# A change to a kernel

A Trainium2 kernel in Tile. Each change is traced through the code before it is run; then its result is given, and at the end why.

## The inputs

From the reference program:

~~~python
D_MODEL = 1024
BATCH = 1
SEQ = 1024
DEPTH = 2
N_MEM = 256
X_HEADS = 4
X_HEAD_DIM = 128
X_WIDTH = X_HEADS * X_HEAD_DIM
MLA_HEADS = 12
QK_NOPE = 128
QK_ROPE = 64
V_HEAD = 128
Q_LORA = 384
KV_LORA = 256
ROPE_THETA = 10000.0
MIX_WIDTH = MLA_HEADS * V_HEAD
INNER = MIX_WIDTH + X_WIDTH
RWKV_HEAD = 64
RWKV_HEADS = MIX_WIDTH // RWKV_HEAD
DECAY_LORA = 64
ICLR_LORA = 64
GN_EPS = 64e-5
NORM_EPS = 1e-6
Q_BLOCK = 128
N_MIXERS = 2
N_MLA = (DEPTH + 1) // 2
N_RWKV = DEPTH // 2
MLA_IN = Q_LORA + KV_LORA + QK_ROPE + X_WIDTH + INNER
RWKV_SHIFT = 3 * MIX_WIDTH + DECAY_LORA + ICLR_LORA
RWKV_IN = RWKV_SHIFT + X_WIDTH + INNER
kernel_name = 'hybrid_mla_rwkv7_memxattn_gated'
_first_inputs = setup_inputs
_narrow_inputs = setup_inputs
~~~

The reference program's inputs, by name, type and shape:

~~~text
x: float32 [1, 1024, 1024]
mem: float32 [1, 256, 1024]
positions: int32 [1, 1024]
norm_g: float32 [2, 1024]
mem_norm_g: float32 [2, 1024]
w_mem_kv: float32 [2, 1024, 1024]
w_in_mla: float32 [1, 1024, 3264]
mla_q_norm_g: float32 [1, 384]
mla_kv_norm_g: float32 [1, 256]
mla_w_uq: float32 [1, 384, 2304]
mla_w_ukv: float32 [1, 256, 3072]
w_in_rwkv: float32 [1, 1024, 7296]
rwkv_mu: float32 [1, 4736]
rwkv_w0: float32 [1, 1536]
rwkv_w2: float32 [1, 64, 1536]
rwkv_a0: float32 [1, 1536]
rwkv_a2: float32 [1, 64, 1536]
rwkv_k_k: float32 [1, 1536]
rwkv_k_a: float32 [1, 1536]
rwkv_r_k: float32 [1, 1536]
rwkv_gn_w: float32 [1, 1536]
rwkv_gn_b: float32 [1, 1536]
w_out: float32 [2, 2048, 1024]
final_g: float32 [1024]
~~~

## The kernel

This version passes the check below. Parts that the changes do not touch are left out, as marked.

~~~python
from contextlib import ExitStack
import numpy as np
import concourse.bass as bass
from concourse import mybir
F32 = mybir.dt.float32
F32R = mybir.dt.float32r
BF16 = mybir.dt.bfloat16
I32 = mybir.dt.int32
AF = mybir.ActivationFunctionType
ALU = mybir.AluOpType
AX = mybir.AxisListType
PSUM = bass.MemoryType.PSUM
DRAM = bass.MemoryType.DRAM
P = 128
T = 512
S = 1024
D = 1024
NH = 12
C0 = float(np.exp(-0.5))
ATT_SCALE = float(192.0 ** -0.5)
MEM_SCALE = float(128.0 ** -0.5)
NEG = -1.0e30
TWO_PI = 6.283185307179586
HALF_PI = 1.5707963267948966
# ... lines 25 to 32 stand in the diff
def interleave(*gens):
    live = [[0, n, g] for g, n in gens]
    while live:
        it = min(live, key=lambda x: (x[0] + 1) / x[1])
        it[0] += 1
        if next(it[2], "end") == "end":
            live.remove(it)
class Build:
    def __init__(self, tc, A, st):
        self.tc, self.nc, self.A = tc, tc.nc, A
# ... lines 43 to 52 stand in the diff
        dt = lambda s: self.dram.tile([P, T], F32, tag=s, name=s)
        self.mkd = [[dt(f"mk{l}{i}") for i in range(2)] for l in range(2)]
        self.mvd = [[dt(f"mv{l}{i}") for i in range(2)] for l in range(2)]
        self.carry = [self.dram.tile([P, P], F32, tag=f"cr{p}", name=f"cr{p}") for p in range(NH)]
        self.setup()
    def name(self, s):
        self.n += 1
# ... lines 60 to 73 stand in the diff
        self.b64 = self.cst[:, CB64 : CB64 + P]
        self.col = lambda i: self.cst[:, CCOL + i : CCOL + i + 1]
        self.eps_n = self.col(1)
        self.eps_g = self.col(2)
        self.omu = self.c([P, 37], F32, "omu")
        nc.vector.tensor_scalar(self.omu[:], self.prm[:, PMU : PMU + 37], -1.0, 1.0, ALU.mult, ALU.add)
        self.oka = self.c([P, 12], F32, "oka")
        nc.vector.tensor_scalar(self.oka[:], self.prm[:, PKA : PKA + 12], -1.0, 1.0, ALU.mult, ALU.add)
    def pc(self, i):
        return self.prm[:, i : i + 1]
    def split(self, hi, lo, src):
        self.nc.scalar.copy(hi, src)
        self.nc.vector.tensor_sub(lo, src, hi.bitcast(F32))
    def split_scaled(self, src, scale, s):
        hi, lo = self.g(dt=F32R, s=s + "h"), self.g(dt=F32R, s=s + "l")
        self.nc.scalar.activation(hi[:], src, AF.Copy, scale=scale)
        self.nc.vector.scalar_tensor_tensor(lo[:], src, scale, hi[:].bitcast(F32), ALU.mult, ALU.subtract)
        return hi, lo
    def split_g(self, src, s):
        hi, lo = self.g(dt=F32R, s=s + "h"), self.g(dt=F32R, s=s + "l")
        self.split(hi[:], lo[:], src)
        return hi, lo
    def weights(self, src, cols=1024):
        nc = self.nc
        raw = self.wp.tile([P, 1024], F32, tag="wr", name=self.name("wr"))
        nc.sync.dma_start(raw[:, :cols], src)
        res = []
# ... lines 101 to 110 stand in the diff
        mm(ps, a[0], b[0], start=start, stop=False)
        mm(ps, a[0], b[1], start=False, stop=False)
        mm(ps, a[1], b[0], start=False, stop=stop)
    def mmt(self):
        return self.mmp.tile([P, T], F32, tag="mm", name=self.name("mm"))
    def gemm(self, ps, w, x, K, cw=128):
        per = T // cw
        for k in range(K):
            hi, lo = w[k // per]
            o = (k % per) * cw
            self.mm3(ps, (hi[:, o : o + cw], lo[:, o : o + cw]), x[k], k == 0, k == K - 1)
    def squares(self, acc, x, N=T):
        nc = self.nc
        if acc is None:
            acc = self.g(s="sqa")
            nc.scalar.activation(acc[:, :N], x, AF.Square)
        else:
            sq = self.g(s="sqb")
            nc.scalar.activation(sq[:, :N], x, AF.Square)
            nc.vector.tensor_add(acc[:, :N], acc[:, :N], sq[:, :N])
        return acc
    def rstd(self, acc, width, aux, N=T):
        nc = self.nc
        ps = aux()
        nc.tensor.matmul(ps[:, :N], self.ones, acc[:, :N], start=True, stop=True)
        std = self.g(s="std")
        nc.scalar.activation(std[:, :N], ps[:, :N], AF.Sqrt, bias=self.eps_n, scale=1.0 / width)
        r = self.g(s="rstd")
        nc.vector.reciprocal(r[:, :N], std[:, :N])
        return r
    def normed(self, x, gcol, r, N=T):
# ... lines 142 to 148 stand in the diff
            t = self.g(s="memr")
            nc.sync.dma_start(t[:], A["memT"][:, i * T : (i + 1) * T])
            raw.append(t)
        half = lambda k: raw[k // 2][:, (k % 2) * 256 : (k % 2) * 256 + 256]
        acc = None
        for k in range(8):
            acc = self.squares(acc, half(k), 256)
        r = self.rstd(acc, D, aux, 256)
        ms = []
        for i in range(4):
            t = self.g(s="mn")
            for j in range(2):
                k = 2 * i + j
                nc.vector.scalar_tensor_tensor(
                    t[:, j * 256 : j * 256 + 256], half(k), self.pc(PMG + l * 8 + k), r[:, :256], ALU.mult, ALU.mult
                )
# ... lines 165 to 170 stand in the diff
                mk.append(self.g([P, 2, 256], s="mk"))
            w = self.weights(A["wmk"][l, h])
            ps = self.mmt()
            self.gemm(ps[:, :256], w, ms, 8)
            nc.scalar.copy(mk[-1][:, h % 2, :], ps[:, :256])
        for cb in range(2):
            ws = self.weights(A["wmv"][l, cb, 0]) + self.weights(A["wmv"][l, cb, 1])
            ps = self.mmt()
            for mb in range(2):
                for k in range(8):
                    hi, lo = ws[k // 2]
                    o = (k % 2) * 256
                    m = tuple(x[:, mb * P : mb * P + P] for x in ms[k])
                    self.mm3(
                        ps[:, mb * 256 : mb * 256 + 256], m, (hi[:, o : o + 256], lo[:, o : o + 256]), k == 0, k == 7
# ... lines 186 to 193 left out
    def softmax(self, segs, out=None):
        nc = self.nc
        sm = self.smp.tile([P, 8], F32, tag="sm", name=self.name("sm"))
        n = len(segs)
        for i, (ps, own, _) in enumerate(segs):
            nc.vector.tensor_reduce(sm[:, i : i + 1], ps[:, :own], AX.X, ALU.max, negate=True)
        if n > 1:
            nc.vector.tensor_tensor(out=sm[:, 0:1], in0=sm[:, 0:1], in1=sm[:, 1:2], op=ALU.min)
        out = out or [self.g(s="p") for _ in segs]
        for i, (p, (ps, own, full)) in enumerate(zip(out, segs)):
            nc.scalar.activation(p[:, :own], ps[:, :own], AF.Exp, bias=sm[:, 0:1], accum_out=sm[:, 2 + i : 3 + i])
            if own < full:
                nc.gpsimd.memset(p[:, own:full], 0.0)
        if n > 1:
            nc.vector.tensor_tensor(out=sm[:, 2:3], in0=sm[:, 2:3], in1=sm[:, 3:4], op=ALU.add)
        nc.vector.reciprocal(sm[:, 4:5], sm[:, 2:3])
        for p, (ps, own, _) in zip(out, segs):
            nc.vector.tensor_scalar_mul(p[:, :own], p[:, :own], sm[:, 4:5])
        return out
    def mem_attn(self, l, h, q, s_tile, pt_tile, o_tile):
        nc = self.nc
        raw = self.g(s="mkr")
        nc.sync.dma_start(raw[:, :256], self.mkd[l][h // 2][:, h % 2 * 256 : h % 2 * 256 + 256])
        src = self.mvd[l][h // 2][:].rearrange("p (b c) -> p b c", b=2)[:, :, h % 2 * P : h % 2 * P + P]
        nc.sync.dma_start(raw[:, 256:].rearrange("p (b c) -> p b c", b=2), src)
        k = self.g(dt=F32R, s="mks")
        self.split(k[:, :256], k[:, 256:], raw[:, :256])
        k = (k[:, :256], k[:, 256:])
        v = self.g([P, 2, 2, P], F32R, s="mvs")
        self.split(v[:, 0], v[:, 1], raw[:, 256:].rearrange("p (b c) -> p b c", b=2))
        pr = []
        for j in range(4):
            ps = s_tile()
            self.mm3(ps[:, :256], (q[0][:, j * P : j * P + P], q[1][:, j * P : j * P + P]), k, True, True)
            if j % 2 == 0:
                p = self.g(s="mp")
            pr.append(p[:, j % 2 * 256 : j % 2 * 256 + 256])
            self.softmax([(ps, 256, 256)], [pr[j]])
        ps_o = o_tile()
        for mb in range(2):
            pt = pt_tile()
            for j in range(4):
                nc.tensor.transpose(pt[:, j * P : j * P + P], pr[j][:, mb * P : mb * P + P], self.ident)
# ... lines 237 to 266 stand in the diff
        with ExitStack() as st:
            pool = lambda name, bufs, **kw: st.enter_context(tc.tile_pool(name=name, bufs=bufs, **kw))
            lp = pool("l0", 1)
            psb = pool("l0b", 3, space=PSUM)
            pst = pool("l0t", 2, space=PSUM)
            pso = pool("l0o", 1, space=PSUM)
            b_tile = lambda: psb.tile([P, T], F32, tag="b", name=self.name("b"))
# ... lines 274 to 293 stand in the diff
                nc.vector.tensor_copy(ang[:], pi[:])
                nc.vector.tensor_scalar_mul(ang[:], ang[:], self.col(0))
                nc.vector.tensor_scalar_mul(n[:], ang[:], 1.0 / TWO_PI)
                ni = self.heap.tile([P, T], I32, tag="g", name=self.name("ni"))
                nc.vector.tensor_copy(ni[:], n[:])
                nc.vector.tensor_copy(n[:], ni[:])
                for rc in (RC1, RC2, RC3):
                    nc.vector.scalar_tensor_tensor(ang[:], n[:], -rc, ang[:], ALU.mult, ALU.add)
                for sg in (1.0, -1.0):
                    nc.vector.tensor_scalar(n[:], ang[:], sg, TWO_PI / 2, ALU.mult, ALU.is_gt)
                    nc.vector.scalar_tensor_tensor(ang[:], n[:], -sg * TWO_PI, ang[:], ALU.mult, ALU.add)
                nc.vector.tensor_scalar(ang[:], ang[:], 3.1415925, -3.1415925, ALU.min, ALU.max)
                sl = slice(hf * T, hf * T + T)
                nc.scalar.activation(sin[:, sl], ang[:], AF.Sin)
# ... lines 308 to 344 stand in the diff
                nc.gpsimd.tensor_mul(sw[:], sw[:], sin[:, sl])
# ... lines 346 to 417 stand in the diff
                    for tb in range(4):
                        ps = self.mmt()
                        for j in range(2):
                            t0 = (tb % 2 * 2 + j) * P
                            for k in range(2):
                                c = ckv[tb // 2][k]
# ... lines 424 to 430 left out
                        hd["v"].append(self.split_g(ps[:], "v"))
                        yield
            def scores(h, gq):
                hd = heads[h]
                hf, nk = gq // 2, (gq + 1) * 256
                mm = nc.tensor.matmul
                res = []
                for j in range(2):
                    q0 = gq % 2 * 256 + j * P
                    own = nk - (1 - j) * P
                    qh, ql = (x[:, q0 : q0 + P] for x in hd["qn"][hf])
                    qs = hd["qr"][hf][:, q0 : q0 + P]
                    segs = []
                    for kh in range((nk + T - 1) // T):
                        k0, n = kh * T, min(T, nk - kh * T)
                        kn = hd["kn"][kh]
                        ps = b_tile()
                        o = ps[:, :n]
                        mm(o, qh, kn[0][:, :n], start=True, stop=False)
                        mm(o, qh, kn[1][:, :n], start=False, stop=False)
                        mm(o, ql, kn[0][:, :n], start=False, stop=False)
                        mm(o, qs, kr[kh][0][:, :n], start=False, stop=False)
                        last = k0 + n == nk
                        mm(o, qs, kr[kh][1][:, :n], start=False, stop=not last)
# ... lines 455 to 461 stand in the diff
                nk = (gq + 1) * 256
                if gq % 2 == 0:
                    hd["gt"], hd["y"] = self.g(s="gt"), self.g(s="y")
                    nc.sync.dma_start(hd["gt"][:], gsp[h][gq // 2][:])
                po = o_tile()
                for kb2 in range(nk // 256):
                    pt = t_tile()
                    for i in range(2):
                        for j in range(2):
                            o, kb = i * 256 + j * P, kb2 * 2 + i
                            src = pr[j][kb // 4][:, kb % 4 * P : kb % 4 * P + P]
                            nc.tensor.transpose(pt[:, o : o + P], src, self.ident)
                    hl = self.split_g(pt[:], "pt")
                    for i in range(2):
                        kb = kb2 * 2 + i
                        v = hd["v"][kb // 2]
                        o = (kb % 2) * 256 + h % 2 * P
                        self.mm3(
                            po[:, :256],
                            (v[0][:, o : o + P], v[1][:, o : o + P]),
                            (hl[0][:, i * 256 : i * 256 + 256], hl[1][:, i * 256 : i * 256 + 256]),
# ... lines 483 to 486 left out
                nc.vector.tensor_mul(hd["y"][:, sl], po[:, :256], hd["gt"][:, sl])
                if gq % 2 == 1:
# ... lines 489 to 500 stand in the diff
            for _ in project(1):
                pass
            att = attend()
            for h in range(NH):
                nxt = project(h + 2) if h + 2 < NH else iter(())
                for i in range(8):
                    next(att)
# ... lines 508 to 514 stand in the diff
            lp = pool("l1", 1)
            ip = pool("l1i", 1)
# ... lines 517 to 520 left out
            a_tile = lambda: psa.tile([P, T], F32, tag="a", name=self.name("a"))
            b_tile = lambda: psb.tile([P, T], F32, tag="b", name=self.name("b"))
            c_tile = lambda: psc.tile([P, T], F32, tag="c", name=self.name("c"))
            y_tile = lambda: psy.tile([P, T], F32, tag="y", name=self.name("y"))
            tl = lambda shape, dt, s: lp.tile(list(shape), dt, tag=s, name=s)
            rmask = tl([P, T], F32, "rmask")
            nc.gpsimd.memset(rmask[:], 1.0)
            nc.gpsimd.memset(rmask[:].rearrange("p (c t) -> p c t", t=64)[:, :, 0:1], 0.0)
            prev = tl([P, 37], F32, "prev")
# ... lines 530 to 535 left out
            self.ysp[1] = [[self.dram.tile([P, T], F32, tag=f"y1_{k}_{hf}", name=f"y1_{k}_{hf}") for hf in range(2)] for k in range(16)]
            am = self.cst[:, CAM : CAM + 256]
            env = dict(rmask=rmask, am=am, ip=ip, a_tile=a_tile, b_tile=b_tile, c_tile=c_tile, y_tile=y_tile)
            xns, twa = [None, None], tl([P, T], F32, "twa")
            items = [dict(AR=ARs[i % 3], XT=XTs[i % 2], U2=U2, p=i % NH, hf=i // NH, twa=twa) for i in range(2 * NH)]
            def proj(i, hf):
                w = self.weights(A["wu1"][i])
                ps = self.mmt()
                self.gemm(ps[:], w, xns[hf], 8)
                return ps
            def shifted(i, hf):
                ps = proj(i, hf)
                t = self.g(s="u")
                nc.scalar.activation(t[:], ps[:], AF.Copy, scale=self.omu[:, i : i + 1])
                mu = self.pc(PMU + i)
                nc.vector.scalar_tensor_tensor(t[:, 1:], ps[:, : T - 1], mu, t[:, 1:], ALU.mult, ALU.add)
                pv = prev[:, i : i + 1]
                nc.vector.scalar_tensor_tensor(t[:, 0:1], pv, mu, t[:, 0:1], ALU.mult, ALU.add)
                if hf == 0:
# ... lines 555 to 565 stand in the diff
                nc.vector.tensor_copy(twa[64:128, :], wa[64:128, :])
            def gate(m, hf):
                ps = proj(41 + m, hf)
                sg = self.g(s="sg")
                nc.scalar.activation(sg[:], ps[:], AF.Silu)
                return sg
            def gated(m, hf, mix, sg):
                nc.vector.tensor_mul(sg[:], mix, sg[:])
                nc.sync.dma_start(self.ysp[1][m][hf][:], sg[:])
            def project(i):
                d = items[i]
                for j, n in enumerate("rkv"):
                    d[n] = shifted(12 * j + d["p"], d["hf"])
                    yield
            def early_gates(*its):
                for i in its:
                    items[i]["sg"] = gate(items[i]["p"], items[i]["hf"])
                    yield
            def scan(i):
                d = items[i]
                if "sg" not in d:
                    d["sg"] = gate(d["p"], d["hf"])
                    yield
                yield from self.scan(d, env)
                gated(d["p"], d["hf"], d["y"][:], d["sg"])
                yield
            def mem_head(h, hf):
                ps = proj(37 + h, hf)
                q = self.split_scaled(ps[:], MEM_SCALE, "qm")
                yield
                sg = gate(12 + h, hf)
                yield
# ... lines 598 to 612 stand in the diff
                if step == NH:
                    begin(1)
                gens = []
                for i, (f, n) in reversed(list(enumerate(stages))):
                    if 0 <= step - i < N:
                        gens.append((f(step - i), n))
# ... lines 619 to 624 stand in the diff
        rmask, am, a_tile = (env[x] for x in ("rmask", "am", "a_tile"))
        nc = self.nc
# ... lines 627 to 633 stand in the diff
        mm(ps[:], w2[0:64, :], twa[0:64, :], start=True, stop=True)
        ACT.activation(sig[:], ps[:], AF.Sigmoid, bias=self.pc(PW0 + p))
        ps = a_tile()
        mm(ps[:], w2[64:128, :], twa[64:128, :], start=True, stop=True)
        ACT.activation(a[:], ps[:], AF.Sigmoid, bias=self.pc(PA0 + p))
        yield
        sq = self.g(s="sq")
        ACT.activation(sq[:], k[:], AF.Square, scale=self.pc(PKK + p))
        ps = a_tile()
# ... lines 643 to 646 left out
        yield
# ... lines 648 to 655 left out
        ps = a_tile()
# ... lines 657 to 677 left out
        SAV, BKT, AM = [], [], []
        for hd in range(2):
# ... lines 680 to 687 left out
        ps = a_tile()
# ... lines 689 to 719 left out
        for b in range(2):
            for i in range(4):
                src = AM[i][32 * b : 32 * b + 32, :, 0:128].rearrange("p c (h t) -> p c h t", h=2)
# ... lines 723 to 725 left out
        for i in range(4):
            src = AM[i][0:32, :, 0:128].rearrange("p c (h t) -> p c h t", h=2)
            ACT.copy(A21[:, 4 * i : 4 * i + 4, :].rearrange("p (c h) t -> p c h t", h=2), src[:, :, :, 32:64])
        d.update(f=f, SAV=SAV, BKT=BKT, AM=AM, bonus=bonus, inv=inv, sysd=sysd)
    def invert(self, d, env):
        XT, U2, inv, sysd = (d[x] for x in ("XT", "U2", "inv", "sysd"))
        A21 = inv[0:32]
        ip, b_tile = env["ip"], env["b_tile"]
        nc = self.nc
        mm = nc.tensor.matmul
# ... lines 736 to 741 left out
        U = ip.tile([P, 32, 8], F32, tag="U", name=self.name("U"))
# ... lines 743 to 745 left out
        for u in range(31, 0, -1):
            if u % 4 == 0:
                yield
            i0 = u // 4
# ... lines 750 to 757 left out
        for ih in range(2):
# ... lines 759 to 762 left out
            for b in range(2):
                src = ps[0:32, :].rearrange("p (i s c) -> p i s c", i=4, c=4)[:, :, b * 16 : b * 16 + 16, :]
# ... lines 765 to 774 left out
        for hd in range(2):
# ... lines 776 to 781 left out
        ps = b_tile()
# ... lines 783 to 795 left out
        ps = b_tile()
        for g4 in range(4):
            mm(ps[0:32, g4 * P : g4 * P + P], M1[:, g4, :], U2[:, g4, :], start=True, stop=True)
        for hd in range(2):
            src = ps[0:32, :].rearrange("p (c h t) -> p c h t", h=2, t=32)
            ACT.copy(XT[hd * 64 : hd * 64 + 32, :, 32:64], src[:, :, hd, :])
    def scan(self, d, env):
        p, hf, AR, XT, f, SAV, BKT, AM, bonus = (d[x] for x in ("p", "hf", "AR", "XT", "f", "SAV", "BKT", "AM", "bonus"))
        c_tile, y_tile = env["c_tile"], env["y_tile"]
        nc = self.nc
        mm = nc.tensor.matmul
# ... lines 807 to 847 left out
        ps = y_tile()
        mm(ps[:], self.b64, yT[:], start=True, stop=True)
        V.tensor_sub(yT[:], yT[:], ps[:])
        ys = self.g(s="ys")
        ACT.activation(ys[:], yT[:], AF.Square)
        ps = y_tile()
        mm(ps[:], self.b64, ys[:], start=True, stop=True)
        ACT.activation(ys[:], ps[:], AF.Sqrt, bias=self.eps_g)
        V.reciprocal(ys[:], ys[:])
        G.tensor_mul(yT[:], yT[:], ys[:])
        V.tensor_scalar(yT[:], yT[:], self.pc(PGW + p), self.pc(PGB + p), ALU.mult, ALU.add)
        G.tensor_add(yT[:], yT[:], bonus[:])
        d["y"] = yT
def trunk(tc, A):
    with ExitStack() as st:
        b = Build(tc, A, st)
        nc = b.nc
        b.layer0()
# ... lines 866 to 881 stand in the diff
    i = np.arange(P)
    c[:, CI : CI + P] = np.eye(P)
    c[:, CONES : CONES + P] = 1.0
    blk = (i[:, None] // 64 == i[None, :] // 64).astype(f)
    c[:, CB : CB + P] = blk
    c[:, CB64 : CB64 + P] = blk / 64
    s, t = i % 64, i % 64
    c[:, CAM : CAM + P] = s[:, None] < t[None, :]
    c[:, CAM + P : CAM + 256] = s[:, None] <= t[None, :]
# ... lines 891 to 894 left out
    c[:, CU : CU + 256] = u.reshape(P, 256)
    c[:, CMASK : CMASK + P] = np.where(i[None, :] > i[:, None], f(NEG), f(0))
    freq = np.power(10000.0, (-np.arange(0, 64, 2, dtype=f) / f(64)).astype(np.float64)).astype(f)
    c[:, CCOL] = np.tile(freq, 4)
# ... lines 899 to 903 left out
def layout(inp):
    a = {k: np.asarray(v) for k, v in inp.items()}
    con = np.ascontiguousarray
    def blocks(w, cw=128):
        K, N = w.shape[0] // P, w.shape[1] // cw
        return con(w.reshape(K, P, N, cw).transpose(2, 1, 0, 3).reshape(N, P, K * cw))
    d = {}
    d["xT"] = con(a["x"][0].T)
    d["memT"] = con(a["mem"][0].T.reshape(8, P, 256).transpose(1, 0, 2).reshape(P, 2048))
    d["pos"] = con(a["positions"].reshape(1, S))
    eo = np.concatenate([np.arange(0, 64, 2), np.arange(1, 64, 2)])
    w = a["w_in_mla"][0]
    cols = np.concatenate([np.arange(640), 640 + eo, 640 + eo, np.arange(704, 3264)])
    d["wu0"] = blocks(w[:, cols])
    w = a["mla_w_uq"][0].reshape(384, NH, 192)
    nope = w[:, :, :128].reshape(384, NH * P)
    rope = w[:, :, 128:][:, :, eo].reshape(384, NH * 64)
    d["wuq"] = blocks(np.concatenate([nope, rope], axis=1))
    w = a["mla_w_ukv"][0].reshape(256, NH, 256)
    d["wkn"] = blocks(w[:, :, :128].reshape(256, NH * P))
    d["wv"] = blocks(w[:, :, 128:].reshape(256, NH * P), 256)
    wm = a["w_mem_kv"]
# ... lines 926 to 932 stand in the diff
            a["mla_kv_norm_g"][0], a["rwkv_mu"][0]]
    vecs += [a["rwkv_" + n][0] for n in ("w0", "a0", "k_k", "k_a", "r_k", "gn_w", "gn_b")]
    d["prm"] = con(np.concatenate([v.reshape(-1, P).T for v in vecs], axis=1))
    d["cst"] = host_constants()
    return d
def kernel(**inputs):
    import concourse.bacc as bacc
    import concourse.tile as tile
    from concourse.bass_utils import run_bass_kernel_spmd
# ... lines 942 to 952 left out
~~~

## The check

Each version is built for the chip and then run in the instruction-level simulator with its race detector on. The run must end, and the outputs must be finite and agree with the reference within bounds. A version can fail by a data race, a semaphore race, a deadlock, NaN or inf, wrong values, a read of memory that it has not written, or a refusal by the build. The simulator fills memory that was never written with NaN and refuses most reads of bytes that still belong to an earlier tile. Tile gives a tile its slot at its first write; tiles of one tag take their slots in the order in which the code first writes them, while other ready work may be reordered; a deadlock over slots is found when the kernel is built. The race detector takes semaphore waits and drains, with what follows from them, as order. Queue order serves between TensorE's matmuls and transposes, except in the row-tile case below; on another engine it does not order a compute instruction's write after an earlier compute instruction's read, whatever the distance. It also counts as data races, when nothing orders them, two engines on one PSUM bank and 32-partition quadrant, reads included; two matmuls from different row tiles of one tiling mode into one bank and quadrant; and two Pool instructions in which different Q7 cores both read or both write the same 16 partitions, the cores being counted from each operand's start partition. A wait on an engine's compute instruction covers its earlier compute instructions. Most reads of SBUF or PSUM bytes last written under another tensor's name are refused, padding included.

## Change 1, to the kernel above

~~~diff
--- before.py
+++ after.py
@@ -25,8 +25,8 @@
 RC1 = 6.28125
 RC2 = float(np.float32(round((TWO_PI - RC1) * 2.0**21) / 2.0**21))
 RC3 = float(np.float32(TWO_PI - RC1 - RC2))
-CI, CONES, CB, CB64, CAM, CU, CMASK, CCOL = 0, 128, 256, 384, 512, 768, 1024, 1152
-NCST = CCOL + 8
+CCOL, CONES, CI, CB, CB64, CAM, CU, CMASK = 0, 8, 136, 264, 392, 520, 776, 1032
+NCST = CMASK + 128
 PNG, PMG, PFG, PQG, PKVG, PMU, PW0 = 0, 16, 32, 40, 43, 45, 82
 PA0, PKK, PKA, PRK, PGW, PGB = PW0 + 12, PW0 + 24, PW0 + 36, PW0 + 48, PW0 + 60, PW0 + 72
 NPRM = PW0 + 84
@@ -43,10 +43,12 @@
         self.n = 0
         pool = lambda name, bufs, **kw: st.enter_context(tc.tile_pool(name=name, bufs=bufs, **kw))
         self.const = pool("const", 1)
-        self.wp = pool("w", 2)
+        self.wp = pool("w", 3)
+        self.w2p = pool("w2", 2)
         self.ws = pool("ws", 4)
         self.smp = pool("sm", 4)
-        self.heap = pool("heap", 65)
+        self.heap = pool("heap", 55)
+        self.heap2 = pool("heap2", 12)
         self.mmp = pool("mmp", 2, space=PSUM)
         self.dram = pool("dram", 1, space=DRAM)
         self.ysp = [None, None]
@@ -60,14 +62,16 @@
         return f"{s}_{self.n}"
     def g(self, shape=(P, T), dt=F32, s="g"):
         return self.heap.tile(list(shape), dt, tag="g", name=self.name(s))
+    def e(self, s, dt=F32):
+        return self.heap2.tile([P, T], dt, tag="e", name=self.name(s))
     def c(self, shape, dt, s):
         return self.const.tile(list(shape), dt, tag=s, name=s)
     def setup(self):
         nc, A = self.nc, self.A
         self.cst = self.c([P, NCST], F32, "cst")
-        nc.sync.dma_start(self.cst[:], A["cst"])
         self.prm = self.c([P, NPRM], F32, "prm")
         nc.sync.dma_start(self.prm[:], A["prm"])
+        nc.sync.dma_start(self.cst[:, :CI], A["cst"][:, :CI])
         self.ident = self.cst[:, CI : CI + P]
         self.ones = self.cst[:, CONES : CONES + P]
         self.bones = self.cst[:, CB : CB + P]
@@ -101,10 +105,11 @@
         for c in range(0, cols, T):
             n = min(T, cols - c)
             hi = self.ws.tile([P, T], F32R, tag="wh", name=self.name("wh"))
-            lo = self.ws.tile([P, T], F32R, tag="wl", name=self.name("wl"))
-            nc.scalar.copy(hi[:, :n], raw[:, c : c + n])
-            nc.gpsimd.tensor_sub(lo[:, :n], raw[:, c : c + n], hi[:, :n].bitcast(F32))
-            res.append((hi, lo))
+            x = raw[:, c : c + n]
+            lo = x.bitcast(F32R)
+            nc.scalar.copy(hi[:, :n], x)
+            nc.gpsimd.tensor_sub(lo, x, hi[:, :n].bitcast(F32))
+            res.append((hi[:], lo))
         return res
     def mm3(self, ps, a, b, start, stop):
         mm = self.nc.tensor.matmul
@@ -142,7 +147,7 @@
         t = self.g(s="nrm")
         self.nc.vector.scalar_tensor_tensor(t[:, :N], x, self.pc(gcol), r[:, :N], ALU.mult, ALU.mult)
         return t
-    def mem_kv(self, l, aux):
+    def mem_norm(self, l, aux):
         nc, A = self.nc, self.A
         raw = []
         for i in range(4):
@@ -165,6 +170,9 @@
             hi, lo = self.split_g(t[:], "m")
             for j in range(2):
                 ms.append((hi[:, j * 256 : j * 256 + 256], lo[:, j * 256 : j * 256 + 256]))
+        return ms
+    def mem_kv(self, l, ms):
+        nc, A = self.nc, self.A
         mk, mv = [], []
         for h in range(4):
             if h % 2 == 0:
@@ -237,30 +245,38 @@
             hl = self.split_g(pt[:], "mpt")
             self.mm3(ps_o[:], (v[:, 0, mb, :], v[:, 1, mb, :]), (hl[0][:], hl[1][:]), mb == 0, mb == 1)
         return ps_o
-    def out_proj(self, l, hf, xin, keep):
+    def out_proj(self, l, hf, xin, fin, groups=(3, 0, 1, 2)):
         nc, A = self.nc, self.A
-        ys = []
-        for k in range(16):
-            t = self.g(s="yr")
-            nc.sync.dma_start(t[:], self.ysp[l][k][hf][:])
-            ys.append(self.split_g(t[:], "y"))
-        acc = None
-        for m in range(8):
-            xr = self.g(s="xr")
-            nc.sync.dma_start(xr[:], xin(m, hf))
-            ws = self.weights(A["wo"][l, m, 0]) + self.weights(A["wo"][l, m, 1])
-            ps = self.mmt()
-            self.gemm(ps[:], ws, [(a[:], b[:]) for a, b in ys], 16)
-            nc.vector.tensor_add(xr[:], ps[:], xr[:])
-            keep(m, xr)
-            acc = self.squares(acc, xr[:])
-        return acc
-    def norm_split(self, load, acc, gcol, aux):
+        xs, acc = [], None
+        for g in groups:
+            ys = []
+            for k in range(4 * g, 4 * g + 4):
+                t, hi = self.e("yr"), self.e("yh", F32R)
+                nc.sync.dma_start(t[:], self.ysp[l][k][hf][:])
+                lo = t[:].bitcast(F32R)
+                self.split(hi[:], lo, t[:])
+                ys.append((hi[:], lo))
+            for m in range(8):
+                if g == groups[0]:
+                    xs.append(self.g(s="xr"))
+                    nc.sync.dma_start(xs[m][:], xin(m, hf))
+                if m % 2 == 0:
+                    ws = self.weights(A["wo"][l, g, m // 2])
+                ps = self.mmt()
+                self.gemm(ps[:], ws[m % 2 : m % 2 + 1], ys, 4)
+                nc.vector.tensor_add(xs[m][:], ps[:], xs[m][:])
+                if g == groups[-1]:
+                    acc = self.squares(acc, xs[m][:])
+                    fin(m, xs[m], acc)
+                yield
+    def norm_split(self, xs, acc, gcol, aux):
         r = self.rstd(acc, D, aux)
         out = []
-        for k in range(8):
-            hi, lo = self.split_g(self.normed(load(k)[:], gcol + k, r)[:], "xn")
-            out.append((hi[:], lo[:]))
+        for k, x in enumerate(xs):
+            self.nc.vector.scalar_tensor_tensor(x[:], x[:], self.pc(gcol + k), r[:], ALU.mult, ALU.mult)
+            hi, lo = self.g(dt=F32R, s="xn"), x[:].bitcast(F32R)
+            self.split(hi[:], lo, x[:])
+            out.append((hi[:], lo))
         return out
     def layer0(self):
         nc, A, tc = self.nc, self.A, self.tc
@@ -274,20 +290,57 @@
             t_tile = lambda: pst.tile([P, T], F32, tag="pt", name=self.name("pt"))
             o_tile = lambda: pso.tile([P, T], F32, tag="po", name=self.name("po"))
             tl = lambda shape, dt, s: lp.tile(list(shape), dt, tag=s, name=s)
-            self.mem_kv(0, b_tile)
-            xn = []
-            for hf in range(2):
-                xs = []
+            xn, rx = [], []
+            def load_x(hf):
+                acc, xs = None, []
+                xn.append(xs)
                 for k in range(8):
                     t = self.g(s="x")
                     nc.sync.dma_start(t[:], A["xT"][k * P : k * P + P, hf * T : hf * T + T])
-                    xs.append(t)
+                    acc = self.squares(acc, t[:])
+                    hi, g = self.g(dt=F32R, s="xh"), self.pc(PNG + k)
+                    nc.scalar.activation(hi[:], t[:], AF.Copy, scale=g)
+                    lo = t[:].bitcast(F32R)
+                    nc.vector.scalar_tensor_tensor(lo, t[:], g, hi[:].bitcast(F32), ALU.mult, ALU.subtract)
+                    xs.append((hi[:], lo))
+                    if k == 7:
+                        rx.append(self.rstd(acc, D, b_tile))
+                    yield
+            def proj(i, hfs=(0, 1)):
+                w = self.weights(A["wu0"][i])
+                res = []
+                for hf in hfs:
+                    ps = self.mmt()
+                    self.gemm(ps[:], w, xn[hf], 8)
+                    t = self.e("u")
+                    nc.vector.tensor_mul(t[:], ps[:], rx[hf][:])
+                    res.append(t)
+                return res
+            raw = [[None] * 6 for _ in range(2)]
+            def low(hf):
+                for i in range(6):
+                    w = self.weights(A["wu0"][i])
+                    ps = self.mmt()
+                    self.gemm(ps[:], w, xn[hf], 8)
+                    t = tl([P, T], F32, f"cl{i}{hf}") if i < 3 else self.g(s="c") if i < 5 else self.e("c")
+                    raw[hf][i] = t
+                    nc.scalar.copy(t[:], ps[:])
+                    nc.vector.tensor_mul(t[:], t[:], rx[hf][:])
+                    yield
+            def lora(i0, n, gcol, hf, alloc):
                 acc = None
-                for t in xs:
+                for t in raw[hf][i0 : i0 + n]:
                     acc = self.squares(acc, t[:])
-                xn.append(self.norm_split(lambda k: xs[k], acc, PNG, b_tile))
+                r = self.rstd(acc, n * P, b_tile)
+                res = []
+                for i, t in enumerate(raw[hf][i0 : i0 + n]):
+                    nc.vector.scalar_tensor_tensor(t[:], t[:], self.pc(gcol + i), r[:], ALU.mult, ALU.mult)
+                    hi, lo = alloc(f"ch{i0 + i}{hf}")[:], t[:].bitcast(F32R)
+                    self.split(hi, lo, t[:])
+                    res.append((hi, lo))
+                return res
             cos, sin = tl([P, S], F32, "cos"), tl([P, S], F32, "sin")
-            for hf in range(2):
+            def tables(hf):
                 pi = self.heap.tile([P, T], I32, tag="g", name=self.name("pos"))
                 nc.sync.dma_start(pi[:], A["pos"][:, hf * T : hf * T + T].broadcast_to([P, T]))
                 ang, n = self.g(s="ang"), self.g(s="rn")
@@ -308,37 +361,9 @@
                 nc.vector.tensor_scalar_mul(sin[:, sl], sin[:, sl], self.col(4))
                 nc.vector.scalar_tensor_tensor(n[:], ang[:], -1.0, ang[:], ALU.mult, ALU.max)
                 nc.scalar.activation(cos[:, sl], n[:], AF.Sin, bias=self.col(3), scale=-1.0)
-            def proj(i, evict):
-                w = self.weights(A["wu0"][i])
-                for hf in range(2):
-                    ps = self.mmt()
-                    self.gemm(ps[:], w, xn[hf], 8)
-                    evict(hf, ps)
-            def lora(i0, n, gcol, tag, alloc):
-                raw = [[None] * n for _ in range(2)]
-                for i in range(n):
-                    def ev(hf, ps, i=i):
-                        t = self.g(s="c")
-                        nc.scalar.copy(t[:], ps[:])
-                        raw[hf][i] = t
-                    proj(i0 + i, ev)
-                res = []
-                for hf in range(2):
-                    acc = None
-                    for t in raw[hf]:
-                        acc = self.squares(acc, t[:])
-                    r = self.rstd(acc, n * P, b_tile)
-                    res.append([])
-                    for i in range(n):
-                        t = self.normed(raw[hf][i][:], gcol + i, r)
-                        hi, lo = (alloc(f"{tag}{x}{hf}{i}") for x in "hl")
-                        self.split(hi[:], lo[:], t[:])
-                        res[hf].append((hi, lo))
-                return res
-            def rope(ps, hf, scale=1.0):
+            def rope(q, hf):
                 sl = slice(hf * T, hf * T + T)
-                q, sw, t = self.g(s="rq"), self.g(s="rs"), self.g(s="rt")
-                nc.scalar.activation(q[:], ps[:], AF.Copy, scale=scale)
+                sw, t = self.g(s="rs"), self.g(s="rt")
                 for b in range(4):
                     nc.sync.dma_start(sw[32 * b : 32 * b + 32, :], q[32 * (b ^ 1) : 32 * (b ^ 1) + 32, :])
                 nc.vector.tensor_mul(t[:], q[:], cos[:, sl])
@@ -346,72 +371,97 @@
                 nc.vector.tensor_add(t[:], t[:], sw[:])
                 return t
             idb, msk = tl([P, P], BF16, "idb"), tl([P, P], BF16, "msk")
+            self.ysp[0] = [[self.dram.tile([P, T], F32, tag=f"y0_{k}_{hf}", name=f"y0_{k}_{hf}") for hf in range(2)] for k in range(16)]
+            gsp = [[self.dram.tile([P, T], F32, tag=f"g0_{k}_{hf}", name=f"g0_{k}_{hf}") for hf in range(2)] for k in range(16)]
+            cq, ckv, kr = [], [], []
+            def lows(hf):
+                cq.append(lora(0, 3, PQG, hf, lambda s: tl([P, T], F32R, s)))
+                yield
+                ckv.append(lora(3, 2, PKVG, hf, lambda s: self.g(dt=F32R, s=s)))
+                yield
+                kr.append(self.split_g(rope(raw[hf][5], hf)[:], "kr"))
+                yield
+            for _ in load_x(0):
+                pass
+            steps = low(0)
+            next(steps)
+            next(steps)
+            nc.sync.dma_start(self.cst[:, CI:], A["cst"][:, CI:])
             nc.vector.tensor_copy(idb[:], self.ident)
             nc.vector.tensor_copy(msk[:], self.cst[:, CMASK : CMASK + P])
-            self.ysp[0] = [[self.dram.tile([P, T], F32, tag=f"y0_{k}_{hf}", name=f"y0_{k}_{hf}") for hf in range(2)] for k in range(16)]
-            gsp = [[self.dram.tile([P, T], F32, tag=f"g0_{k}_{hf}", name=f"g0_{k}_{hf}") for hf in range(2)] for k in range(16)]
-            gates = {}
+            interleave((load_x(1), 8), (steps, 4))
             def gate(m):
-                def ev(hf, ps):
-                    t = self.g(s="sg")
-                    nc.scalar.activation(t[:], ps[:], AF.Silu)
-                    if m < 12:
+                res = proj(10 + m)
+                for t in res:
+                    nc.scalar.activation(t[:], t[:], AF.Silu)
+                return res
+            def mem_heads():
+                for h in range(4):
+                    qs = [self.split_scaled(t[:], MEM_SCALE, "qm") for t in proj(6 + h)]
+                    yield
+                    gates = gate(12 + h)
+                    yield
+                    for hf in range(2):
+                        q = (qs[hf][0][:], qs[hf][1][:])
+                        po = self.mem_attn(0, h, q, b_tile, t_tile, o_tile)
+                        y = self.g(s="y")
+                        nc.vector.tensor_mul(y[:], po[:], gates[hf][:])
+                        nc.sync.dma_start(self.ysp[0][12 + h][hf][:], y[:])
+                        yield
+            def gates():
+                for m in range(12):
+                    for hf, t in enumerate(gate(m)):
                         nc.sync.dma_start(gsp[m][hf][:], t[:])
-                    else:
-                        gates[m, hf] = t
-                proj(10 + m, ev)
-            for h in range(4):
-                gate(12 + h)
-                qs = [None, None]
-                def ev_q(hf, ps):
-                    qs[hf] = self.split_scaled(ps[:], MEM_SCALE, "qm")
-                proj(6 + h, ev_q)
-                for hf in range(2):
-                    q = (qs[hf][0][:], qs[hf][1][:])
-                    po = self.mem_attn(0, h, q, b_tile, t_tile, o_tile)
-                    y = self.g(s="y")
-                    nc.vector.tensor_mul(y[:], po[:], gates[12 + h, hf][:])
-                    nc.sync.dma_start(self.ysp[0][12 + h][hf][:], y[:])
-            cq = lora(0, 3, PQG, "cq", lambda s: tl([P, T], F32R, s))
-            ckv = lora(3, 2, PKVG, "ckv", lambda s: self.g(dt=F32R, s=s))
-            kr = []
-            def ev_kr(hf, ps):
-                kr.append(self.split_g(rope(ps, hf)[:], "kr"))
-            proj(5, ev_kr)
-            for m in range(12):
-                gate(m)
-            c_at = lambda c, hf: [(t[0][:], t[1][:]) for t in c[hf]]
+                    yield
+            tables(0)
+            steps = low(1)
+            interleave((steps, 3), (lows(0), 3))
+            ms, early = [], gates()
+            def memory():
+                ms.extend(self.mem_norm(0, b_tile))
+                yield
+                tables(1)
+                yield
+            interleave((steps, 3), (memory(), 2))
+            for _ in range(2):
+                next(early)
+            self.mem_kv(0, ms)
+            interleave((mem_heads(), 16), (early, 10), (lows(1), 9))
             heads = [dict() for _ in range(NH)]
             def project(h):
                 hp, hd = h // 2, heads[h]
+                rot = []
                 if h % 2 == 0:
                     w = self.weights(A["wuq"][12 + hp], 384)
                     hd["qr"], heads[h + 1]["qr"] = [], []
                     for hf in range(2):
                         ps = self.mmt()
-                        self.gemm(ps[:], w, c_at(cq, hf), 3)
-                        t = rope(ps, hf, ATT_SCALE)
-                        a, b = self.g(dt=F32R, s="qsa"), self.g(dt=F32R, s="qsb")
-                        nc.scalar.copy(a[0:64, :], t[0:64, :])
-                        nc.scalar.copy(b[64:128, :], t[64:128, :])
-                        nc.vector.tensor_sub(a[64:128, :], t[0:64, :], a[0:64, :].bitcast(F32))
-                        nc.vector.tensor_sub(b[0:64, :], t[64:128, :], b[64:128, :].bitcast(F32))
-                        hd["qr"].append(a)
-                        heads[h + 1]["qr"].append(b)
+                        self.gemm(ps[:], w, cq[hf], 3)
+                        q = self.g(s="rq")
+                        nc.scalar.activation(q[:], ps[:], AF.Copy, scale=ATT_SCALE)
+                        rot.append(rope(q, hf))
                         yield
                 hd["qn"], hd["kn"] = [], []
                 w = self.weights(A["wuq"][h], 384)
                 for hf in range(2):
                     ps = self.mmt()
-                    self.gemm(ps[:], w, c_at(cq, hf), 3)
+                    self.gemm(ps[:], w, cq[hf], 3)
                     hd["qn"].append(self.split_scaled(ps[:], ATT_SCALE, "qn"))
                     yield
                 w = self.weights(A["wkn"][h], 256)
                 for hf in range(2):
                     ps = self.mmt()
-                    self.gemm(ps[:], w, c_at(ckv, hf), 2)
+                    self.gemm(ps[:], w, ckv[hf], 2)
                     hd["kn"].append(self.split_g(ps[:], "kn"))
                     yield
+                for t in rot:
+                    a, b = self.g(dt=F32R, s="qsa"), self.g(dt=F32R, s="qsb")
+                    nc.scalar.copy(a[0:64, :], t[0:64, :])
+                    nc.scalar.copy(b[64:128, :], t[64:128, :])
+                    nc.vector.tensor_sub(a[64:128, :], t[0:64, :], a[0:64, :].bitcast(F32))
+                    nc.vector.tensor_sub(b[0:64, :], t[64:128, :], b[64:128, :].bitcast(F32))
+                    hd["qr"].append(a)
+                    heads[h + 1]["qr"].append(b)
                 if h % 2 == 0:
                     w = self.weights(A["wv"][hp], 512)[0]
                     hd["v"] = heads[h + 1]["v"] = []
@@ -455,7 +505,7 @@
                         if last:
                             mm(ps[:, own - k0 - P : own - k0], idb[:], msk[:], start=False, stop=True)
                         segs.append((ps, min(n, own - k0), n))
-                    res.append(self.softmax(segs))
+                    res.append(self.softmax(segs, [self.e("p") for _ in segs]))
                 return res
             def values(h, gq, pr):
                 hd = heads[h]
@@ -489,12 +539,13 @@
                     nc.sync.dma_start(self.ysp[0][h][gq // 2][:], hd["y"][:])
             def attend():
                 tasks = [(h, gq) for h in range(NH) for gq in range(4)]
-                pr = scores(*tasks[0])
+                ahead = 2
+                prs = [scores(*t) for t in tasks[:ahead]]
                 for i, t in enumerate(tasks):
-                    nxt = scores(*tasks[i + 1]) if i + 1 < len(tasks) else None
-                    yield
-                    values(*t, pr)
-                    pr = nxt
+                    if i + ahead < len(tasks):
+                        prs.append(scores(*tasks[i + ahead]))
+                    yield
+                    values(*t, prs[i])
                     yield
             for _ in project(0):
                 pass
@@ -508,7 +559,7 @@
                     next(nxt, None)
                 for _ in nxt:
                     pass
-    def layer1(self, x1, accs):
+    def layer1(self, x1, first, second):
         nc, A, tc = self.nc, self.A, self.tc
         with ExitStack() as st:
             pool = lambda name, bufs, **kw: st.enter_context(tc.tile_pool(name=name, bufs=bufs, **kw))
@@ -555,11 +606,14 @@
                     nc.vector.tensor_copy(pv, ps[:, T - 1 :])
                 return t
             def begin(hf):
-                def load(k):
-                    t = self.g(s="x1")
-                    nc.sync.dma_start(t[:], x1(k, hf))
-                    return t
-                xns[hf] = self.norm_split(load, accs[hf], PNG + 8, a_tile)
+                if hf == 0:
+                    xns[0] = self.norm_split(first[0][0], first[0][1], PNG + 8, a_tile)
+                else:
+                    xs = []
+                    for k in range(8):
+                        xs.append(self.g(s="x1"))
+                        nc.sync.dma_start(xs[k][:], x1(k, 1))
+                    xns[1] = self.norm_split(xs, first[1][1], PNG + 8, a_tile)
             def low_rank(hf):
                 wa = shifted(36, hf)
                 nc.scalar.activation(twa[0:64, :], wa[0:64, :], AF.Tanh)
@@ -598,15 +652,37 @@
                 po = self.mem_attn(1, h, (q[0][:], q[1][:]), a_tile, a_tile, y_tile)
                 gated(12 + h, hf, po[:], sg)
             def memory():
-                self.mem_kv(1, a_tile)
-                yield
+                self.mem_kv(1, self.mem_norm(1, a_tile))
+                yield
+            def finish(hf):
+                res = [[], None]
+                def fin(m, t, acc):
+                    res[0].append(t)
+                    res[1] = acc
+                yield from self.out_proj(1, hf, x1, fin)
+                r = self.rstd(res[1], D, self.mmt)
+                for m, x in enumerate(res[0]):
+                    nc.vector.scalar_tensor_tensor(x[:], x[:], self.pc(PFG + m), r[:], ALU.mult, ALU.mult)
+                    nc.sync.dma_start(A["out"][m * P : m * P + P, hf * T : hf * T + T], x[:])
+                yield
+            def part(gen, n):
+                for _ in range(n):
+                    next(gen, None)
+                    yield
             N = 2 * NH
             stages = [(project, 4), (lambda i: self.prep(items[i], env), 18), (lambda i: self.invert(items[i], env), 13), (scan, 13)]
             extra = {1: [(memory(), 1)]}
+            add = lambda step, gen, n: extra.setdefault(step, []).append((gen, n + 1))
+            for step, n in enumerate((12, 12, 8)):
+                add(step, part(second, n), n)
             for h in range(4):
-                extra.setdefault(8 + h, []).append((mem_head(h, 0), 4))
-                extra.setdefault(N - 1 + h, []).append((mem_head(h, 1), 4))
-            extra[11].append((early_gates(9, 10, 11), 4))
+                add(8 + h, mem_head(h, 0), 3)
+                add(NH + 1 + h, mem_head(h, 1), 3)
+            halves = [finish(0), finish(1)]
+            for i in range(8):
+                add(N - 1 + i // 2, part(halves[0], 4), 4)
+            for i in range(4):
+                pass
             begin(0)
             low_rank(0)
             for step in range(N + 3):
@@ -619,6 +695,9 @@
                 interleave(*gens, *extra.get(step, []))
                 if step == NH:
                     low_rank(1)
+            for g in halves:
+                for _ in g:
+                    pass
     def prep(self, d, env):
         p, r, k, v, AR = (d[x] for x in ("p", "r", "k", "v", "AR"))
         twa = d["twa"]
@@ -627,7 +706,7 @@
         mm = nc.tensor.matmul
         V, G, ACT = nc.vector, nc.gpsimd, nc.scalar
         ck = lambda t: t[:].rearrange("p (c t) -> p c t", t=64)
-        w2 = self.wp.tile([P, P], F32, tag="w2", name=self.name("w2"))
+        w2 = self.w2p.tile([P, P], F32, tag="w2", name=self.name("w2"))
         nc.sync.dma_start(w2[:], self.A["w2a2"][:, p * P : p * P + P])
         sig, a = self.g(s="sig"), self.g(s="a")
         ps = a_tile()
@@ -866,16 +945,17 @@
         x1d = [[b.dram.tile([P, T], F32, tag=f"x1_{m}_{hf}", name=f"x1_{m}_{hf}") for hf in range(2)] for m in range(8)]
         xT = lambda m, hf: A["xT"][m * P : m * P + P, hf * T : hf * T + T]
         x1 = lambda m, hf: x1d[m][hf][:]
-        spill = lambda hf: lambda m, t: nc.sync.dma_start(x1(m, hf), t[:])
-        accs = [b.out_proj(0, hf, xT, spill(hf)) for hf in range(2)]
-        b.layer1(x1, accs)
-        for hf in range(2):
-            xs = [None] * 8
-            acc = b.out_proj(1, hf, x1, xs.__setitem__)
-            r = b.rstd(acc, D, b.mmt)
-            for m, x in enumerate(xs):
-                t = b.normed(x[:], PFG + m, r)
-                nc.sync.dma_start(A["out"][m * P : m * P + P, hf * T : hf * T + T], t[:])
+        first = [[[], None], [[], None]]
+        def keep(hf):
+            def fin(m, t, acc):
+                nc.sync.dma_start(x1(m, hf), t[:])
+                first[hf][0].append(t)
+                first[hf][1] = acc
+            return fin
+        halves = [b.out_proj(0, hf, xT, keep(hf)) for hf in range(2)]
+        for _ in halves[0]:
+            pass
+        b.layer1(x1, first, halves[1])
 def host_constants():
     f = np.float32
     c = np.zeros((P, NCST), f)
@@ -926,7 +1006,7 @@
     d["wmk"] = np.stack([blocks(wm[l][:, :512]) for l in range(2)])
     d["wmv"] = con(np.stack([blocks(wm[l][:, 512:], 256) for l in range(2)]).reshape(2, 2, P, 2, 1024).transpose(0, 1, 3, 2, 4))
     wo = np.stack([blocks(a["w_out"][l]) for l in range(2)])
-    d["wo"] = con(wo.reshape(2, 8, P, 2, 1024).transpose(0, 1, 3, 2, 4))
+    d["wo"] = con(wo.reshape(2, 4, 2, P, 4, 512).transpose(0, 4, 1, 3, 2, 5).reshape(2, 4, 4, P, 1024))
     d["wu1"] = blocks(a["w_in_rwkv"][0])
     d["w2a2"] = con(np.concatenate([a["rwkv_w2"][0], a["rwkv_a2"][0]], axis=0))
     vecs = [a["norm_g"][0], a["norm_g"][1], a["mem_norm_g"][0], a["mem_norm_g"][1], a["final_g"], a["mla_q_norm_g"][0],
~~~

### Trace

1. The diff, in order.
- Constants: `CCOL, CONES, CI, ...` are renumbered and `NCST = CMASK + 128`.
- Pools: `w` goes 2→3, `w2` becomes its own pool, `heap` goes 65→55, `heap2` (12 slots, tag `e`) is new, and tag `wl` is gone.
- `setup` loads only columns below `CI`. The rest is loaded in `layer0`.
- `weights`: `lo` now lives in `raw`.
- `mem_kv` is split into `mem_norm` and `mem_kv`.
- `out_proj` becomes a generator over four groups with `e` tiles and a re-blocked `wo`. `norm_split` works in place.
- `layer0`: `load_x`, `proj`, `low`, `lora`, `tables`, `lows` and new interleaving. The x norm is applied after the matmul.
- `project` delays the `qr` split, and `attend` looks two tasks ahead.
- `layer1`: `begin`, `finish`, `part` and a new `extra` table. The `early_gates(9, 10, 11)` entry is removed, and `for i in range(4): pass` is added.
- `trunk` hands `halves[1]` to layer 1.

2. Constants. The ranges are CCOL 0–7, CONES 8–135, CI 136, CB 264, CB64 392, CAM 520, CU 776, CMASK 1032–1159, so NCST = 1160. Is anything at or above 136 read early? `load_x(0)` uses `ones`, `eps_n` and `prm`, and two steps of `low(0)` use none of the rest. The second load precedes `idb`. `nc.sync.dma_start(self.cst[:, CI:], ...)` closes this.

3. SBUF. Before: 65·2 + 2·4.5 + 8·2 = 155 KiB. After: 55·2 + 12·2 + 3·4 + 2·0.5 + 4·2 = 155 KiB. The layer-0 low-rank tiles are 12 both times. Growth is zero.

4. In-place splits. Does `lo = x.bitcast(F32R)` lose its source too soon? `copy(hi, x)` runs first, and the subtract needs `hi`, so it follows that read. The matmul reads bytes written as F32R in the same tile. Legal, and correctly ordered.

5. Post-matmul norm. `hi + lo = x*g`, and `r` depends only on the token and is equal on all partitions. `ps * rx[hf]` therefore gives the normed projection. The `wo` layout is (l, group, m pair, P, 2·512): `.transpose(0, 4, 1, 3, 2, 5)` puts m%2 ahead of the 512 columns, and `ws[m % 2 : m % 2 + 1]` with K=4 and `per`=4 selects it. Values agree.

6. Generators in layer 0. `interleave` runs until every entry ends, so the first interleave exhausts `low(1)` and the second finds it ended. `lows(1)` runs after `tables(1)`. `kr` and `ckv` are appended in hf order.

7. Slots of `g` in layer 0. x and hi 32, rx 2, raw c 4, ckv[0] hi 2, kr[0] 2: 42. `mem_norm` adds at most 11, and `tables(1)` beside 8 `ms` tiles adds 12, giving 54. In `mem_heads` after `lows(1)`: 46 held, 4 `qm`, v, two p, two pt = 55. It fits exactly.

8. Slots in attention. `e`: three score sets ahead are 4+4+2 = 10 of 12. `g` at the start of an odd head: 12 (ckv, kr) + 1 old `b` + 8 v + 6 qn/kn + 20 for the next pair = 47. Then qn adds 2, gt and y 2, and another qn 2, making 53 in code order. Does that hang? `scores(h, 3)` needs only `e`, `b` and `sm` tiles, so it is ready work that can go ahead and free the head's qn and kn. No cycle is seen here.

9. Weight slots with `out_proj` suspended. After an even m, one `wh` is held, and `mem_kv`'s value part wants four of four. In step 1, `memory()` has key 1/1. `part(second, 12)` has weight 13 and reaches 13/13 only after 12 calls. The tie goes to `memory()`, earlier in the list, with 24 nexts done: an even boundary, nothing held. Closed by `(gen, n + 1)`.

10. Layer-1 dependencies. `second` gets 12+12+8 = 32 nexts by step 2, so `x1(k, 1)` and `first[1][1]` exist before `begin(1)` at step 12. `finish(0)` starts at step 23, after item 11's scan at step 14. `mem_head(h, 1)` runs at steps 13–16, after `low_rank(1)`. Nothing is read early.

11. The removed entry. `early_gates(9, 10, 11)` in step 11 computed the last hf-0 gates before `begin(1)`. Now `scan` finds `"sg" not in d` and calls `gate(d["p"], d["hf"])` → `proj(41 + m, 0)` → `xns[0]`. Item i scans at step i+3, so items 9, 10 and 11 read `xns[0]` at steps 12, 13 and 14. Values stay right because the list persists, but the 16 tiles of `xns[0]` live until step 14. `begin(1)` at step 12 makes 16 more: 32 of 55 slots.

12. What else is held at `begin(1)`? Item 11's r, k, v are 3. Items 9 and 10 each carry the outputs of `d.update(f=f, SAV=SAV, BKT=BKT, AM=AM, bonus=bonus, ...)`. `AM` is indexed 0..3, which is 4 tiles; SAV and BKT are 2 tiles each; f and bonus are in addition. Those allocations are left out. If they come from `g`, as a 512-column tile would, that is about 10 per item, so 20. Total 32 + 3 + 20 + r = 56, above 55.

13. Can reordering rescue it? `xns[0]` is freed only by the scan gates, whose `sg` tiles come later in tag order than `begin(1)`'s tiles. Item 9's tiles are freed by its scan, which needs new `g` tiles (`ys`), also later in the order. At step 13 the load grows: 32 + about 20 for items 10 and 11 + item 12 in `prep` + item 13's three + `mem_head(0, 1)` with `qm`, `sg`, k, v and p. That is well above 55, and each release lies behind a blocked first write. Unlike step 8, the freeing work itself needs `g` slots.

14. The end. `finish(0)` adds 8 `xr` beside 16 of `xns[1]` while the pipeline drains. That is lighter than step 13.

15. Weighing. Values, early reads and total space close. PSUM pools are unchanged, and Tile orders the new accesses. The one fault is slot pressure on tag `g` at steps 12–14: ten slots fewer, with two normed inputs live together because the early gates vanished. The per-item count rests partly on unprinted lines, but the excess at step 13 is large. The forecast is a slot deadlock found at build. Should it pass instead, the riskiest point would be those same steps.

Verdict before the run: it deadlocks (chance of passing: 24 in 100).

### Result

The version deadlocked.

~~~text
DeadlockException: Deadlock detected!
Tile w2_3679_18326 (needed by I-18327, InstDMACopy from kernel.py::710) is waiting for a slot of tag 'w2' of pool 'w2' (bufs=2); all of that tag's slots are held by w2_3403_17006, w2_3541_17666.
Tile mm_3357_16740 (needed by I-16741, InstMatmult from kernel.py::116) is waiting for a slot of tag 'mm' of pool 'mmp' (bufs=2); all of that tag's slots are held by mm_3299_16471, mm_3324_16583.
Tile yr_4768_23530 (needed by I-23532, InstDMACopy from kernel.py::255) is waiting for a slot of tag 'e' of pool 'heap2' (bufs=12); all of that tag's slots are held by yh_4622_22827, yh_4624_22832, yh_4626_22837, yh_4628_22842, yh_4765_23521, yh_4767_23526, yr_4621_22826, yr_4623_22831, yr_4625_22836, yr_4627_22841, yr_4764_23520, yr_4766_23525.
Tile a_3293_16456 (needed by I-16462, InstActivation from kernel.py::717) is waiting for a slot of tag 'g' of pool 'heap' (bufs=55); all of that tag's slots are held by AM_3081_15489, AM_3088_15517, AM_3095_15538, AM_3126_15678, AM_3219_16152, AM_3226_16180, AM_3233_16201, AM_3264_16341, BKT_3056_15355, BKT_3064_15388, BKT_3194_16018, BKT_3202_16051, SAV_3053_15344, SAV_3054_15347, SAV_3191_16007, SAV_3192_16010, inv_3266_16344, rk_3019_15164, rk_3157_15827, sig_3292_16455, u_3168_15891, u_3207_16086, u_3238_16236, x1_3272_16399, x1_3273_16401, x1_3274_16403, x1_3275_16405, x1_3276_16407, x1_3 [cut]
Tile wr_3408_17016 (needed by I-17017, InstDMACopy from kernel.py::103) is waiting for a slot of tag 'wr' of pool 'w' (bufs=3); all of that tag's slots are held by wr_3354_16732, wr_3380_16846, wr_3398_16967.
Tile wh_3399_16969 (needed by I-16970, InstTensorCopy from kernel.py::110) is waiting for a slot of tag 'wh' of pool 'ws' (bufs=4); all of that tag's slots are held by wh_3355_16734, wh_3356_16737, wh_3381_16848, wh_3382_16851.
[cut]
~~~

## Trying a fix

Steps 11 to 13 found it: `a_3293` (tag `g`, 55 slots) waits in `prep` behind the `x1` tiles of `begin(1)`, because `xns[0]` outlives step 11 without `early_gates`. The list is cut; its printed `AM`, `SAV` and `BKT` tiles match. Gates move to idle `e` slots, likewise before `xns[1]` ends.

~~~diff
--- before.py
+++ after.py
@@ -619,7 +619,7 @@
                 nc.scalar.activation(twa[0:64, :], wa[0:64, :], AF.Tanh)
                 nc.vector.tensor_copy(twa[64:128, :], wa[64:128, :])
-            def gate(m, hf):
+            def gate(m, hf, alloc=None):
                 ps = proj(41 + m, hf)
-                sg = self.g(s="sg")
+                sg = (alloc or self.g)(s="sg")
                 nc.scalar.activation(sg[:], ps[:], AF.Silu)
                 return sg
@@ -634,5 +634,5 @@
             def early_gates(*its):
                 for i in its:
-                    items[i]["sg"] = gate(items[i]["p"], items[i]["hf"])
+                    items[i]["sg"] = gate(items[i]["p"], items[i]["hf"], self.e)
                     yield
             def scan(i):
@@ -682,6 +682,6 @@
             for i in range(8):
                 add(N - 1 + i // 2, part(halves[0], 4), 4)
-            for i in range(4):
-                pass
+            for step in (NH - 1, N - 1):
+                add(step, early_gates(step - 2, step - 1, step), 3)
             begin(0)
             low_rank(0)
~~~

All readers of `xns[0]` now end in step 11, so its 16 `g` slots are free before `begin(1)`. Three gates in `e` meet no other `e` tile at steps 11 to 14; at the end, 8 `out_proj` tiles plus 3 gates make 11 of 12. Weight slots stay within four. The main remaining risk is step 23, where `finish(0)` adds 8 `xr` tiles while `xns[1]` still lives and left-out temporaries are uncounted. A pass is likelier than not. Chance of passing: 77 in 100.

The patched version was refused by the build.

~~~text
DOES NOT COMPILE: [INTERNAL_ERROR] [NCC_INLA001] Unhandled exception with message: === BIR verification failed ===
Reason: Instruction output is consumed by FP32r matmult I-268 but is not rounded to FP32r
Instruction: I-190
Opcode: DMACopy
Instruction Source: (DMACopy: I-190)Source Kernel "kernel:"File "kernel.py",line 299
Output index: 0
Argument AP:
Access Pattern: [[512,128],[1,512]]
Offset: 0
Memory Location: {x_1_189}@SB<0,48032>(128x2048)#Internal DebugInfo: <x_1_189||[128, 512]>
[cut]
~~~

### A second try, on top of the first

The first fault is gone: the slot allocation completed, and a later build stage now refuses one that it hid. `x_1_189` is the first tile of `load_x`; DMA I-190 fills it as F32, then the vector instruction overwrites it through `t[:].bitcast(F32R)`, and `gemm` reads that low part as F32R. The overwrite does not excuse the earlier unrounded writer. Change 1 set this off; the same in-place overwrite stands in `weights`, `lora`, `out_proj` and `norm_split`. Every such low part is bound for `mm3`, likely also at the left-out value projection. Separate low tiles would cost SBUF or slots in five places. Reading both operands of the two cross products as F32 in `mm3` cures all of them and keeps the tiles in place; high parts have only rounded writers.

~~~diff
--- before.py
+++ after.py
@@ -115,6 +115,6 @@
         mm = self.nc.tensor.matmul
         mm(ps, a[0], b[0], start=start, stop=False)
-        mm(ps, a[0], b[1], start=False, stop=False)
-        mm(ps, a[1], b[0], start=False, stop=stop)
+        mm(ps, a[0].bitcast(F32), b[1].bitcast(F32), start=False, stop=False)
+        mm(ps, a[1].bitcast(F32), b[0].bitcast(F32), start=False, stop=stop)
     def mmt(self):
         return self.mmp.tile([P, T], F32, tag="mm", name=self.name("mm"))
~~~

No F32R matmul in the printed lines then reads a tile that a DMA or an F32 instruction wrote. The same stored bits are multiplied, so values should hold, and no tile, slot or byte is added. F32 matmuls already serve in `rstd`, and one score group already mixes BF16 with F32R. Risks are a left-out direct matmul on a low part, a changed instruction order, and values never yet simulated after change 1. A pass is somewhat likelier than not. Chance of passing: 72 in 100.

The patched version passed the check.

The run confirms both repairs together; the patched version was not run on a chip. It cures both faults for the check. It gives up F32R for two of `mm3`'s three products, also where the low part has its own tile. The gates at `N - 1` are unproven alone. The second try's "would cost SBUF or slots in five places" is too broad: in `norm_split` the F32 tile can go after its split, so nothing lasting is added. Its word on the value projection is a guess at left-out lines.

## Why change 1 failed

Two rules decide the case. By the check's statement, tiles of one tag are first written in code order, so slots cannot go to the later gates and scans that would release `xns[0]`. Before the change, `early_gates(9, 10, 11)` ended those reads before `begin(1)`.

The second rule is borne out by the build's refusal: a tile that an F32R matmul reads must not be filled unrounded by a DMA from a kernel input, as `x_1_189` is by I-190. A later rounded overwrite does not excuse such an earlier DMA. The trace took the in-place split of step 4 for legal because order and bytes were right, but this rule looks at every writer of the tile. Before the change the raw data and `lo` had tiles of their own, as in `weights` with tag `wl`. The patch keeps the shared tiles and makes their readers F32 matmuls, to which the rule does not apply.

On a chip. The build stops while the instructions are being ordered, so no program exists and nothing reaches a chip.

The trace in hindsight. The forecast of a deadlock was right, and steps 11 to 13 decided it. Step 12's "about 10 per item, so 20" is false: the message shows 9 for each of two items, 18, plus one `inv`. Its "+ r = 56" is also false: the holders are listed in name order, and no `rstd` tile stands between `rk` and `sig`. The end of the list is cut, so the 32 tiles of the two normed inputs are taken from the code; they fill the 55 slots exactly. The count is 32 + 3 + 18 + 1 + 1 `sig` = 55, with `a` the 56th. Step 12 rested on left-out allocations, as it said, and the message settles that `AM`, `BKT` and `SAV` come from `g`. The block comes already at step 12's `prep`, before step 13's larger load.

Step 4's "Legal, and correctly ordered" is false in its first word: the build refused the in-place split once the deadlock was gone. So step 15's "The one fault is slot pressure" is false too. The patched version is free of both faults.

To carry over. When a change removes an early computation that was the last reader of a large tile set, find the new last reader. Then count that tag's live slots at the point where the next set is allocated, in first-write order. When a tile is reused in place under another dtype, check every writer of the tile against what its readers demand, not only the last one.
